# A change to a kernel

A Trainium2 kernel in Tile for eight cores. Each change is traced through the code before it is run; then its result is given, and at the end why.

## The inputs

From the reference program:

~~~python
D_MODEL = 1024
BATCH = 1
SEQ = 256
DEPTH = 2
D_MIX = D_MODEL
GLA_HEADS = 4
GLA_DV = 64
GLA_DK = GLA_DV // 2
GLA_GATE_RANK = 16
GLA_TAU = 16.0
GLA_CHUNK = 64
CONV_CH = D_MIX // 4
CONV_WIDTH = 31
SWA_Q_HEADS = 8
SWA_KV_HEADS = 2
SWA_HEAD_DIM = 64
SWA_WINDOW = 128
SWA_BLOCK = 128
D_FF = 2816
RMS_EPS = 1e-6
LN_EPS = 1e-5
kernel_name = "hybrid_gla_conformer_swa_macaron"
_drawn_inputs = setup_float32
def setup_float32(seed: int = 0) -> dict:
    key = jax.random.key(0)
    ks = jax.random.split(key, 16)
    f32 = jnp.float32
    d_in = sum(_in_proj_widths())
    nrm = lambda k, shape, scale: jax.random.normal(k, shape, f32) * scale
    return {
        "x": jax.random.normal(ks[0], (BATCH, SEQ, D_MODEL), f32),
        "norm_g": 1.0 + nrm(ks[1], (DEPTH, 6, D_MODEL), 0.05),
        "ffn_w_gate": nrm(ks[2], (DEPTH, 2, D_MODEL, D_FF), D_MODEL ** -0.5),
        "ffn_w_up": nrm(ks[3], (DEPTH, 2, D_MODEL, D_FF), D_MODEL ** -0.5),
        "ffn_w_down": nrm(ks[4], (DEPTH, 2, D_FF, D_MODEL), D_FF ** -0.5),
        "w_in": nrm(ks[5], (DEPTH, D_MODEL, d_in), D_MODEL ** -0.5),
        "gla_w_gate2": nrm(ks[6], (DEPTH, GLA_GATE_RANK, GLA_HEADS * GLA_DK), GLA_GATE_RANK ** -0.5),
        "gla_b_gate": nrm(ks[7], (DEPTH, GLA_HEADS * GLA_DK), 0.1),
        "gla_norm_g": 1.0 + nrm(ks[8], (DEPTH, GLA_HEADS, GLA_DV), 0.05),
        "conv_w": nrm(ks[9], (DEPTH, CONV_WIDTH, CONV_CH), CONV_WIDTH ** -0.5),
        "conv_b": nrm(ks[10], (DEPTH, CONV_CH), 0.02),
        "conv_ln_g": 1.0 + nrm(ks[11], (DEPTH, CONV_CH), 0.05),
        "conv_ln_b": nrm(ks[12], (DEPTH, CONV_CH), 0.02),
        "swa_sinks": nrm(ks[13], (DEPTH, SWA_Q_HEADS), 0.5),
        "w_out": nrm(ks[14], (DEPTH, D_MIX, D_MODEL), D_MIX ** -0.5),
    }
def setup_float32(seed=0):
    import zlib
    import numpy as np
    out = dict(_drawn_inputs(seed))
    spreads = {}
    factors = {'conv_ln_b': 4.034}
    for name, (base, spread) in spreads.items():
        noise = np.random.default_rng([zlib.crc32(name.encode()), seed]).standard_normal(out[name].shape)
        drawn = base * np.exp(spread * noise) if base else spread * noise
        out[name] = __import__('jax').numpy.asarray(drawn.astype(out[name].dtype))
    for name, factor in factors.items():
        out[name] = (out[name] * factor).astype(out[name].dtype)
    return out
def setup_inputs():
    return {k: jnp.asarray(v).astype(jnp.bfloat16) for k, v in setup_float32(0).items()}
~~~

## The kernel

This version passes the check below. Parts that the changes do not touch are left out, as marked.

~~~python
import numpy as np
import ml_dtypes
from concourse import mybir
import concourse.bass as bass
BF = mybir.dt.bfloat16
F32 = mybir.dt.float32
AF = mybir.ActivationFunctionType
OP = mybir.AluOpType
AX8 = ("core_a", "core_b", "hbm")
AX4 = ("core_a", "core_b")
G8 = [list(range(8))]
CH = [(0, 128), (128, 128), (256, 96)]
SYNC = mybir.DependencyInfo(mybir.DependencyClass.Sync, mybir.DependencyReason.DATA)
def input_shard_spec():
    return {
        "ffn_w_gate": (None, None, None, AX8),
        "ffn_w_up": (None, None, None, AX8),
        "ffn_w_down": (None, None, AX8, None),
        "gla_w_gate2": (None, None, AX4),
        "gla_b_gate": (None, AX4),
        "gla_norm_g": (None, AX4, "hbm"),
        "conv_w": (None, None, AX8),
        "conv_b": (None, AX8),
        "conv_ln_g": (None, AX8),
        "conv_ln_b": (None, AX8),
        "swa_sinks": (None, AX8),
    }
# ... lines 28 to 45 left out
    bias = np.stack([np.where(ok, (2.0 ** -(h + 1)) * dist, 1e30) for h in range(8)])
# ... lines 47 to 55 left out
class Op:
    bonus, dummy, cols, mode = 0.0, None, 0.0, None
    def __init__(self, eng, run, outs, ins, dur):
        self.eng, self.run, self.outs, self.ins, self.dur = eng, run, outs, ins, dur
def _is_ap(x):
    return hasattr(x, "tensor") and hasattr(x, "ap")
def _box(ap):
    d = ap.ap
    ps = max(d[0][0], 1)
    p0, f0 = divmod(ap.offset, ps)
    f1 = f0 + sum((n - 1) * st for st, n in d[1:]) + 1
    if "PSUM" in str(ap.space).upper() or ".PS" in str(ap.space).upper():
        return (ap.tensor.name, 0, 128, 0, 1 << 30)
    return (ap.tensor.name, p0, p0 + d[0][1], f0, f1)
def _free(ap):
    n = 1
    for _, c in ap.ap[1:]:
        n *= c
    return n
class Rec:
    def __init__(self, key, eng):
        self.key, self.e, self.idle = key, eng, None
    def __getattr__(self, name):
        fn = getattr(self.e, name)
        key = self.key
        def call(*a, **k):
# ... lines 82 to 85 left out
            if name == "tensor_tensor_reduce":
                outs.append(ins.pop())
            n = max(_free(x) for x in (outs[0], *ins)) if key != "PE" else _free(outs[0])
            fast = 1.0
            if key == "DVE":
                vs = [x for x in (*outs, *ins) if _free(x) > 1]
                flat = all(_box(x)[4] != 1 << 30 and x.ap[-1][0] == 1 for x in vs)
                half = all("16" in str(x.dtype) for x in vs)
                if flat and name in ("tensor_scalar", "tensor_copy"):
                    fast = 4.0 if half else 2.0
                elif flat and half and name == "tensor_tensor":
                    fast = 2.0
            wide = 0.05 if ins and _box(ins[0])[4] == 1 << 30 else 0.093
            dur = {"PE": max(0.028, n / 1950), "ACT": wide + n / 1200, "DVE": 0.065 + n / 960 / fast, "POOL": 0.3 + n * 0.0007}[key]
            if key == "ACT":
                dur += 0.093 * (("accum_out" in k) + any(_is_ap(k.get(x)) for x in ("scale", "bias")))
            if key == "PE" and "float32" in str(ins[0].dtype):
                dur *= 4
            op = Op(key, lambda: fn(*a, **k), [_box(x) for x in outs], [_box(x) for x in ins], dur)
            if key == "PE":
                op.cols = n * ins[0].shape[0] / 128
                up = lambda v: 32 if v <= 32 else 64 if v <= 64 else 128
                op.mode = (up(ins[0].shape[0]), up(aps[0].shape[0]), op.ins[0][1], op.outs[0][1])
            if key == "PE" and k.get("start") and len(aps[0].shape) == 2 and aps[0].shape[1] <= 128 and self.idle is not None:
                m, w = aps[0].shape
                op.fill = w
                op.dummy = lambda: fn(aps[0], lhsT=self.idle[:, 0:m], rhs=self.idle[:, 0:w], start=True, stop=True)
            return op
        return call
def urgent(g, p):
    r = None
    while True:
        try:
            it = g.send(r)
        except StopIteration as e:
            return e.value
        if isinstance(it, list):
            it[0].bonus = p
        elif hasattr(it, "eng"):
            it.bonus = p
        r = yield it
class Send:
    bonus = 0.0
    def __init__(self, run, dst, src, kind):
        self.run, self.eng, self.kind = run, "POOL", kind
        self.outs, self.ins, self.dur = [_box(dst)], [_box(src)], 0.06
class Load:
    eng, bonus, outs, ins = "SP", 0.0, (), ()
    def __init__(self, run, gap):
        self.run, self.gap = run, gap
class Sched:
    PHASE = 8.7
    LAT = {"PE": 0.2, "ACT": 0.145, "DVE": 0.13, "POOL": 0.15, "DMA": 0.0}
    def __init__(self):
        self.loads, self.last, self.busy = [], (-1.0, None), {}
        self.free = {"SP": 0.0, "PE": 0.0, "ACT": 0.0, "DVE": 0.0, "POOL": 0.0}
        self.w, self.r, self.alias = {}, {}, {}
        self.dma, self.mode = 0.0, None
    def _hits(self, table, box):
        for b, t, e in table.get(self.alias.get(box[0], box[0]), ()):
            if b[1] < box[2] and box[1] < b[2] and b[3] < box[4] and box[3] < b[4]:
                yield t, e
    def load(self, ap, dur, arrive=None):
        if arrive is None:
            self.free["SP"] += 0.45
            self.dma = max(self.dma, self.free["SP"] + 0.6) + dur
            arrive = self.dma + 0.9
        self.w.setdefault(_box(ap)[0], []).append((_box(ap), arrive, "DMA"))
    def ready(self, ops, eng):
        t = 0.0
        for op in ops:
            for b in op.ins:
                for end, e in self._hits(self.w, b):
                    if not (eng == "PE" and e == "PE"):
                        t = max(t, end + self.LAT[e])
            for b in op.outs:
                for table in (self.w, self.r):
                    for end, e in self._hits(table, b):
                        if e != eng:
                            t = max(t, end + self.LAT[e])
        return t
    def note(self, op, end, eng=None):
        eng = eng or op.eng
        for table, boxes in ((self.w, op.outs), (self.r, op.ins)):
            for b in boxes:
                q = table.setdefault(self.alias.get(b[0], b[0]), [])
                q[:] = [x for x in q if x[0] != b][-40:]
                q.append((b, end, eng))
    def start(self, item):
        ops = item if isinstance(item, list) else [item]
        e = ops[0].eng
        return max(self.ready(ops, e), self.free[e])
    def rate(self, t):
        return 1950 if self.busy.get(int((t + self.PHASE) / 3.4133) - 1, 0) >= 3060 else 1200
    def count(self, t, cols):
        k = int((t + self.PHASE) / 3.4133)
        self.busy[k] = self.busy.get(k, 0) + cols
    def emit(self, item, t):
        ops = item if isinstance(item, list) else [item]
        if ops[0].eng == "PE" and ops[0].dummy is not None:
            w, f = ops[0].fill, self.free["PE"] + 0.1
            while True:
                d = max(0.028, w / self.rate(f))
                if f + d > t - 0.25 - 0.1 * (t - self.free["PE"]):
                    break
                ops[0].dummy()
                self.count(f, w)
                f += d
        for op in ops:
            if isinstance(op, Send):
                self.free["POOL"] = t + op.dur
                go = t + 0.45
                d = 0.73 if op.kind else 0.37
                while self.loads and self.loads[0] <= go:
                    self.dma = max(self.dma, self.loads.pop(0)) + 0.55
                go = max(go, self.dma)
                op.run()
                self.dma = go + d
                self.note(op, go + d + 0.35, "DMA")
                res = None
            elif isinstance(op, Load):
                ap = op.run(self.last)
                if ap is not None:
                    self.loads.append(t + 1.3)
                    self.load(ap, 0, max(self.dma, t + 1.3) + 1.5)
                self.free["SP"] = t + op.gap
                res = None
            else:
                d = op.dur
                if op.eng == "PE":
                    if self.rate(t) < 1900:
                        d *= 1.62
                    if op.mode != self.mode:
                        d += 0.1
                        self.mode = op.mode
                    self.count(t, op.cols)
                t += d
                self.free[op.eng] = t
                res = op.run()
                if t > self.last[0]:
                    self.last = (t, res)
                self.note(op, t)
        return res
    def go(self, gens):
        live = [dict(g=g, item=None, kids=None, par=None, pr=i) for i, g in enumerate(gens)]
        for x in list(live):
            self.step(x, None, live)
        while live:
            best = None
            for x in live:
                if callable(x["item"]) and x["item"]():
                    self.step(x, None, live)
                    best = 0
                    break
                if x["item"] is None or callable(x["item"]):
                    continue
                st = self.start(x["item"])
                it = x["item"]
                k = (st - (it[0] if isinstance(it, list) else it).bonus, x["pr"])
                if best is None or k < best[0]:
                    best = (k, x)
            if best == 0:
                continue
            assert best is not None, "stuck"
            x = best[1]
            st = self.start(x["item"])
            self.step(x, self.emit(x["item"], st), live)
    def step(self, x, res, live):
        try:
            it = x["g"].send(res)
        except StopIteration:
            live.remove(x)
            p = x["par"]
            if p is not None:
                p["kids"] -= 1
                if p["kids"] == 0:
# ... lines 262 to 276 left out
def kernel(tc, ins, outs):
    nc = tc.nc
    V, A, P, T, S = nc.vector, nc.scalar, nc.gpsimd, nc.tensor, nc.sync
# ... lines 280 to 284 left out
    with (
        tc.sbuf_pool(name="wts", bufs=1) as wp,
        tc.sbuf_pool(name="tmp", bufs=2) as tp,
        tc.psum_pool(name="ps", bufs=1) as pp,
    ):
        turn = [0]
        def ps(shape, name):
            turn[0] += 1
            return pp.tile(shape, F32, name=name, tag=f"b{turn[0] % 2}{turn[0] // 2 % 4}", bufs=1)
        def tmp(shape, dt, name, bufs=2):
            return tp.tile(shape, dt, name=name, tag=name, bufs=bufs)
        sch = Sched()
        V_, A_, P_, T_ = Rec("DVE", V), Rec("ACT", A), Rec("POOL", P), Rec("PE", T)
        def ld(o, i, dur):
            S.dma_start(out=o, in_=i)
            sch.load(o, dur)
        A.preload_act_table_set("natural_log_exp_and_others")
        pid = S.partition_id()
        xn = [tp.tile([128, 1024], BF, name=f"xn{h}", tag=("xna", "xb2")[h], bufs=1) for h in range(2)]
        ld(xn[0][:], x_d[0, 0:128, :], 0.76)
        first = wp.tile([128, 192], BF, name="first")
        ld(first[:], first_d[:, :], 0.14)
        ld(xn[1][:], x_d[0, 128:256, :], 0.76)
        ident, eye4, selc = first[:, 0:128], first[:, 128:160], first[0:32, 160:192]
        ng = wp.tile([96, 128], BF, name="ng")
        A.dma_start(out=ng[:], in_=ins["norm_g"].rearrange("l i (c p) -> (l i c) p", p=128))
        wg, wu, wd, wd2 = {}, {}, {}, {}
        loads = {}
        def ffn_tiles(f):
            wg[f] = wp.tile([128, 8, 352], BF, name=f"wg{f}")
            wu[f] = wp.tile([128, 8, 352], BF, name=f"wu{f}")
            wd[f] = wp.tile([128, 2, 1024], BF, name=f"wd{f}")
            wd2[f] = wp.tile([96, 1024], BF, name=f"we{f}")
        def ffn_loads(f):
# ... lines 319 to 323 left out
            for k in range(0, 8, 2):
                r.append((wg[f][:, k:k + 2, :], gd[:, k:k + 2, :]))
                r.append((wu[f][:, k:k + 2, :], ud[:, k:k + 2, :]))
            for c in range(2):
                r.append((wd[f][:, c, :], dd[128 * c:128 * c + 128, :]))
            r.append((wd2[f][:], dd[256:352, :]))
            return r
        for f in range(2):
            ffn_tiles(f)
# ... lines 333 to 335 left out
        for n, (o, i) in enumerate(ffn_loads(0)):
            ld(o, i, 0.55 if n < 8 else 0.75)
        xo = wp.tile([32, 1024], BF, name="xo")
        for h in range(2):
            ld(xo[16 * h:16 * h + 16, :], x_d[0, bass.ds(pid * 16 + 128 * h, 16), :], 0.1)
        wm, wr, wn, wo = [], [], [], []
        for l in range(2):
            wm.append(wp.tile([128, 8, 176], BF, name=f"wm{l}"))
            wr.append(wp.tile([128, 8, 4, 4, 32], BF, name=f"wr{l}"))
            wn.append(wp.tile([128, 8, 160], BF, name=f"wn{l}"))
            wo.append(wp.tile([128, 1024], BF, name=f"wo{l}"))
        def mix_loads(l):
            wi = ins["w_in"][l].rearrange("(k p) f -> p k f", p=128)
            h, q = pid // 2, pid // 4
            seg = lambda off, n: wi[:, :, bass.ds(off, n)]
            r = [
                (wm[l][:, :, 160:176], wi[:, :, 768:784]),
                (wm[l][:, :, 128:160], seg(pid * 32 + 512, 32)),
                (wr[l][:, :, 1, 0, :], seg(pid * 32 + 1040, 32)),
                (wr[l][:, :, 0, 0, :], seg(pid * 32 + 784, 32)),
                (wr[l][:, :, 2, 0, :], seg(h * 32 + 128, 32)),
                (wr[l][:, :, 3, 0, :], seg(h * 32, 32)),
                (wm[l][:, :, 0:64], seg(pid * 64 + 1296, 64)),
                (wm[l][:, :, 64:128], seg(q * 64 + 1808, 64)),
                (wn[l][:, :, 0:64], seg(q * 64 + 1936, 64)),
                (wn[l][:, :, 64:96], seg(pid * 32 + 256, 32)),
                (wn[l][:, :, 96:128], seg(h * 128 + 288 - pid * 32, 32)),
            ]
            wod = ins["w_out"][l]
            r.append((wo[l][0:32, :], wod[bass.ds(pid * 32, 32), :]))
            r.append((wo[l][32:64, :], wod[bass.ds(pid * 32 + 256, 32), :]))
            r.append((wo[l][64:128, :], wod[bass.ds(pid * 64 + 512, 64), :]))
            return r
        def mix_fix(l, P=P):
            r = []
            for j in (1, 0, 2, 3):
                r.append(P.tensor_copy(wr[l][:, :, j, 1:4, :], wr[l][:, :, j, 0:1, :].broadcast_to([128, 8, 3, 32])))
            r.append(P.tensor_copy(wn[l][:, :, 128:160], wr[l][:, :, 2, 0, :]))
            return r
        cst = wp.tile([128, 1792], BF, name="cst")
        tk, tqb, tsuf, cmask = cst[:, 0:1024], cst[:, 1024:1280], cst[:, 1280:1408], cst[:, 1408:1536]
        grp, off = cst[:, 1536:1664], cst[:, 1664:1792]
        swb = wp.tile([128, 256], BF, name="swb")
        cw = wp.tile([32, 2, 32], BF, name="cw")
        V.memset(cw[:], 0.0)
        P.dma_start(out=cw[0:31, :, :], in_=ins["conv_w"].rearrange("l w c -> w l c"))
        pvb = wp.tile([64, 8], BF, name="pvb")
        P.dma_start(out=pvb[0:32, 0:2], in_=ins["gla_norm_g"].rearrange("l a p -> p (l a)"))
        P.dma_start(out=pvb[32:64, 2:4], in_=ins["conv_b"].rearrange("l p -> p l"))
        P.dma_start(out=pvb[32:64, 4:6], in_=ins["conv_ln_g"].rearrange("l p -> p l"))
        P.dma_start(out=pvb[32:64, 6:8], in_=ins["conv_ln_b"].rearrange("l p -> p l"))
        snb = wp.tile([128, 2], BF, name="snb")
        P.dma_start(out=snb[:], in_=ins["swa_sinks"].rearrange("l a -> (l a)").partition_broadcast(128))
        g2 = wp.tile([128, 2, 32], BF, name="g2")
        P.dma_start(out=g2[32:48, :, :], in_=ins["gla_w_gate2"].rearrange("l k f -> k l f"))
        P.dma_start(out=g2[48:49, :, :], in_=ins["gla_b_gate"].rearrange("l f -> (l f)").rearrange("(a l f) -> a l f", a=1, l=2))
        ld(swb[:], bias_d[bass.ds(pid, 1)].rearrange("a p f -> (a p) f"), 0.2)
        ld(cst[:], cst_d[:, :], 1.4)
        ones = wp.tile([128, 128], BF, name="ones")
        V.memset(ones[:], 1.0 / 1024)
        one1 = wp.tile([128, 32], BF, name="one1")
        V.memset(one1[:], 1.0)
        o64 = wp.tile([64, 32], BF, name="o64")
        V.memset(o64[:], 1.0 / 64)
        onf = wp.tile([128, 32], F32, name="onf")
        V.memset(onf[:], 1.0 / 4096)
        eps6 = wp.tile([128, 1], F32, name="eps6")
        V.memset(eps6[:], 1e-6)
        eps5 = wp.tile([128, 1], F32, name="eps5")
        V.memset(eps5[:], 1e-5)
        gl = []
        for h in range(2):
            gl.append(wp.tile([128, 128], BF, name=f"gl{h}"))
            P.memset(gl[h][32:64, :], 1.0)
        U = []
        for l in range(2):
            U.append(wp.tile([128, 288], BF, name=f"U{l}"))
            P.memset(U[l][:], 0.0)
        gn = wp.tile([128, 12, 8], F32, name="gn")
        xr = [wp.tile([128, 8, 16], F32, name=f"xr{h}") for h in range(2)]
        h0 = [wp.tile([128, 8, 128], BF, name=f"h0{h}") for h in range(2)]
        pv = wp.tile([64, 8], F32, name="pv")
        sn = wp.tile([128, 2], F32, name="sn")
        nb = wp.tile([64, 4], F32, name="nb")
        V.memset(nb[0:32, :], 0.0)
        fft = [[wp.tile([128, 257], F32, name=f"ff{l}{h}") for h in range(2)] for l in range(2)]
        wkt = [wp.tile([64, 256], BF, name=f"kt{l}") for l in range(2)]
        dg = [wp.tile([128, 8, 32], BF, name=f"dg{l}") for l in range(2)]
        hT = {}
        def bc(g, n):
            return g.unsqueeze(2).broadcast_to([128, 8, n])
        r1 = [wp.tile([128, 8, 128], BF, name=f"ra{i}") for i in range(12)]
        r2 = [wp.tile([128, 8, 128], BF, name=f"rb{i}") for i in range(10)]
        rs = [wp.tile([128, 256], F32, name=f"rs{i}") for i in range(4)]
        fin = [wp.tile([128, 1024], BF, name=f"fin{i}") for i in range(2)]
# ... lines 431 to 438 left out
        ) as cc:
            sem = iter(cc.sems)
            def loader():
                def run(last):
                    if sent[0] >= 39 and done[0] < 2 or sent[0] >= 50 and done[1] < 2:
                        return None
                    o, i = queue.pop(0)
                    d = S.dma_start(out=o, in_=i)
                    tc.add_manual_dep(d.ins, last[1].ins.name, SYNC, reason="paced")
                    sent[0] += 1
                    return o
                while queue:
                    k = sent[0]
                    yield Load(run, 0.6 if k < 14 else 1.4)
                    if sent[0] > k and sent[0] in nfix:
                        for op in mix_fix(nfix[sent[0]], P_):
                            yield op
                        fixed.append(1)
            def exch(dst, src, big=True, **kw):
                def run():
                    s = next(sem)
                    inc = cc.remote_dma_broadcast_einops(dst, src, remote_sem=s, **kw)
                    cc.wait_inc(s, inc, acquire=[dst])
                return Send(run, dst, src, big)
            def half(h):
                fl = set()
                need = lambda k: (lambda: k in fl)
                def tmp(shape, dt, name, bufs=1):
                    t = tp.tile(shape, dt, name=name, tag=f"{name}{h}", bufs=bufs)
                    sch.alias[_box(t[:])[0]] = f"{name}{h}"
                    return t
                def ps(i, shape, name):
                    t = pp.tile(shape, F32, name=name, tag=f"b{h}{i}", bufs=1)
                    sch.alias[_box(t[:])[0]] = f"b{h}{i}"
                    return t
                def sigm(t, shape, name, rows=slice(None)):
                    e = tmp(shape, F32, name)
                    yield A_.activation(e[rows], t, AF.Exp, scale=-1.0)
                    yield A_.activation(e[rows], e[rows], AF.Ln, bias=1.0)
                    yield A_.activation(e[rows], e[rows], AF.Exp, scale=-1.0)
                    return e
                def rsqrt(out, in_, name, eps=eps6):
                    n, p0 = in_.shape[-1], in_.shape[0]
                    t = tmp([128, n], F32, name)
                    yield A_.activation(t[0:p0], in_, AF.Ln, bias=eps[0:p0, 0:1])
                    yield A_.activation(out, t[0:p0], AF.Exp, scale=-0.5)
                def push(da, db, dst):
                    snd = tmp([128, 8, 8, 16], BF, "snd")
                    yield A_.activation(snd[:, :, 0:4, :].rearrange("p s c t -> p c s t"),
                                        da[:].rearrange("p c (s t) -> p c s t", t=16), AF.Copy)
                    yield V_.tensor_copy(snd[:, :, 4:6, :].rearrange("p s c t -> p c s t"),
                                         db[:, 0:2].rearrange("p c (s t) -> p c s t", t=16))
                    yield A_.activation(snd[:, :, 6:8, :].rearrange("p s c t -> p c s t"),
                                        db[:, 2:4].rearrange("p c (s t) -> p c s t", t=16), AF.Copy)
                    yield exch(dst[:], snd[:].rearrange("p s c t -> p s (c t)"), rearrange="R P S F -> S P R F")
                def ffn(f, dst):
# ... lines 495 to 498 left out
                    G = {}
                    def pe():
                        for nm, w, bs in (("g", wg[f], (0, 1)), ("u", wu[f], (2, 3))):
                            for i, cs in enumerate(((0, 1), (2,))):
                                p_ = G[nm, i] = ps(bs[i], [128, 2, 128], nm)
                                for c in cs:
                                    o, m = CH[c]
                                    yield [T_.matmul(p_[0:m, c - cs[0], :], lhsT=w[:, k, o:o + m], rhs=rhs(k), start=k == 0, stop=k == 7) for k in range(8)]
                                fl.add((nm, i))
                    def sil(i, cs):
                        n, m = len(cs), slice(0, CH[cs[-1]][1])
                        yield need(("g", i))
                        t = tmp([128, n, 128], F32, f"ft{i}")
                        yield V_.tensor_scalar(t[m], G["g", i][m, 0:n], -40.0, None, OP.max)
                        s_ = yield from sigm(t[m], [128, n, 128], f"ff{i}", m)
                        yield V_.tensor_tensor(t[m], t[m], s_[m], OP.mult)
                        yield need(("u", i))
                        yield V_.tensor_tensor(act[m, cs[0]:cs[-1] + 1, :], t[m], G["u", i][m, 0:n], OP.mult)
                        fl.add(("a", i))
                    def down():
                        yield need(("a", 0))
                        D = [ps(0, [128, 4, 128], "da"), None]
                        mm = lambda c, j: T_.matmul(
                            D[c // 4][:, c % 4, :],
                            lhsT=wd[f][:, j, 128 * c:128 * c + 128] if j < 2 else wd2[f][:, 128 * c:128 * c + 128],
                            rhs=act[0:CH[j][1], j, :], start=j == 0, stop=j == 2)
                        yield need(("a", 1))
                        yield [mm(c, j) for c in range(4) for j in range(3)]
                        D[1] = ps(1, [128, 4, 128], "db")
                        yield [mm(c, j) for c in range(4, 8) for j in range(3)]
                        G["d"] = D
# ... lines 530 to 532 left out
                def post(src, gi, last, dst):
# ... lines 534 to 571 left out
                    v = dst[:].rearrange("p r (c t) -> p r c t", t=16)
                    hT[h] = lambda k: v[:, :, k, :]
                    hT[h, "r"] = v
                def mixer(l, dst, rst):
                    fl.clear()
                    yield lambda: len(fixed) > l and setup
                    rhs, src = hT[h], hT[h, "r"]
                    lo, t0 = 256 - 128 * (h + 1), 128 * h
                    c32 = slice(32, 64)
                    oc = tmp([128, 128], BF, "oc")
                    zc, zz = tmp([64, 128], F32, "zc"), tmp([64, 128], F32, "zz")
                    G = {}
                    def proj(p_, w):
                        return [T_.matmul(p_, lhsT=w(k), rhs=rhs(k), start=k == 0, stop=k == 7) for k in range(8)]
                    rp = lambda j: (lambda k: wr[l][:, k, j].rearrange("p a b -> p (a b)"))
                    def pe():
                        pga = ps(2, [128, 256], "pga")
                        G["pg"], G["pa"] = pga[:, 0:128], pga[:, 128:256]
                        yield proj(G["pa"], rp(0))
                        yield proj(G["pg"], rp(1))
                        fl.add("pg")
                        pzz = ps(0, [128, 160], "pz")
                        G["pz"], G["z"] = pzz[0:48, 0:128], pzz[:, 128:160]
                        yield proj(G["pz"], lambda k: wm[l][:, k, 128:176])
                        fl.add("pz")
                        pkq = ps(1, [128, 256], "pkq")
                        G["pk"], G["pq"] = pkq[:, 0:128], pkq[:, 128:256]
                        yield proj(G["pk"], rp(2))
                        yield proj(G["pq"], rp(3))
                        fl.add("pk")
                        p1n = ps(3, [128, 288], "p1")
                        G["p1"], G["pn"] = p1n[:, 0:128], p1n[:, 128:288]
                        yield proj(G["p1"], lambda k: wm[l][:, k, 0:128])
                        yield need("hc")
                        yield [T_.matmul(G["pn"], lhsT=G["hc"][:, k].rearrange("p r t -> p (r t)"), rhs=wn[l][:, k, :], start=k == 0, stop=k == 7) for k in range(8)]
                        fl.add("pn")
                    def hcopy():
                        hc = G["hc"] = tmp([128, 8, 8, 16], BF, "hc")
                        yield P_.tensor_copy(hc[:], src.rearrange("p r c t -> p c r t"))
                        fl.add("hc")
                    def gate():
                        yield need("pz")
                        z, pz = G["z"], G["pz"]
                        yield V_.tensor_copy(gl[h][32:48, :], pz[32:48, :])
                        yield T_.matmul(z, lhsT=gl[h][32:49, :], rhs=g2[32:49, l, :], start=True, stop=True)
                        az = tmp([128, 32], F32, "az")
                        yield A_.activation(az[:], z, AF.Abs)
                        yield A_.activation(az[:], az[:], AF.Exp, scale=-1.0)
                        yield A_.activation(az[:], az[:], AF.Ln, bias=1.0)
                        gz = tmp([128, 32], F32, "gz")
                        yield V_.scalar_tensor_tensor(gz[:], z, 0.0, az[:], OP.min, OP.subtract)
                        gb = tmp([128, 4, 32], BF, "gb")
                        G["gb"] = gb
                        yield V_.tensor_scalar(gb[:], gz[:].unsqueeze(1).broadcast_to([128, 4, 32]), -76.8, None, OP.max)
                        yield V_.tensor_scalar(zc[0:32], pz[0:32, :], -40.0, None, OP.max)
                        dk = ps(0, [128, 512], "dk")
                        yield [T_.matmul(dk[32 * s:32 * s + 32, 0:256], lhsT=gb[:, 0, :], rhs=tk[:, 256 * s:256 * s + 256], start=True, stop=True) for s in range(4)] + [
                            T_.matmul(dk[:, 256:512], lhsT=gb[:].rearrange("p a b -> p (a b)"), rhs=tqb, start=True, stop=False),
                            T_.matmul(dk[:, 256:384], lhsT=grp, rhs=off, start=False, stop=True)]
                        ek = tmp([128, 512], F32, "ek")
                        yield A_.activation(ek[:], dk[:], AF.Exp)
                        yield need("pk")
                        kk = tmp([128, 2, 128], BF, "kk")
                        yield V_.tensor_tensor(kk[:], ek[:, 0:256].rearrange("p (a t) -> p a t", a=2), G["pk"].unsqueeze(1).broadcast_to([128, 2, 128]), OP.mult)
                        qq = tmp([128, 2, 128], BF, "qq")
                        yield V_.scalar_tensor_tensor(qq[:], ek[:, 256:512].rearrange("p (a t) -> p a t", a=2), 32 ** -0.5,
                                                      G["pq"].unsqueeze(1).broadcast_to([128, 2, 128]), OP.mult, OP.mult)
                        ato = ps(1, [128, 384], "at")
                        at, og, om = ato[:, 0:128], ato[0:64, 128:256], ato[0:32, 256:384]
                        ev = lambda v, a: v.rearrange("p (i a t) -> p i a t", a=2, t=16)[:, :, a, :]
                        yield [T_.matmul(ev(at, a), lhsT=kk[:, a, :], rhs=ev(qq[:, 0, :], a), start=True, stop=True) for a in range(2)]
                        atb = tmp([128, 128], BF, "atb")
                        yield V_.tensor_tensor(atb[:], at, cmask, OP.mult)
                        yield need("nt")
                        nt = nat[h, l]
                        if h == 1:
                            yield lambda: l in st_
                        yield [T_.matmul(og, lhsT=nt[:, 64:128], rhs=atb[:], start=True, stop=h == 0)] + (
                            [T_.matmul(og, lhsT=st_[l][:], rhs=qq[0:32, 1, :], start=False, stop=True)] if h else [])
                        osq = tmp([64, 128], BF, "osq")
                        yield A_.activation(osq[:], og, AF.Square)
                        yield T_.matmul(om, lhsT=o64[:], rhs=osq[:], start=True, stop=True)
                        orr = tmp([32, 128], F32, "orr")
                        ou = tmp([32, 128], F32, "ou")
                        yield V_.scalar_tensor_tensor(ou[:], og[0:32, :], pv[0:32, l:l + 1], zc[0:32], OP.mult, OP.mult)
                        yield from rsqrt(orr[:], om, "lo")
                        yield P_.tensor_tensor(zz[0:32, :], ou[:], orr[:], OP.mult)
                        fl.add("oc0")
                    def state():
                        yield need("lm")
                        yield need("oc0")
                        gb, nt = G["gb"], nat[h, l]
                        sus = ps(2, [128, 96], "su")
                        su, sp_ = sus[:, 0:32], sus[0:32, 32:96]
                        yield T_.matmul(su, lhsT=tsuf, rhs=gb[:, 0, :], start=True, stop=True)
                        es = tmp([128, 32], F32, "es")
                        yield A_.activation(es[:], su, AF.Exp)
                        kh = tmp([128, 32], BF, "kh")
                        yield V_.tensor_tensor(kh[:], es[:], nt[:, 128:160], OP.mult)
                        yield T_.matmul(sp_, lhsT=kh[:], rhs=nt[:, 64:128], start=True, stop=True)
                        stt = tmp([32, 64], BF, "stt")
                        yield V_.tensor_copy(stt[:], sp_)
                        st_[l] = stt
                    def conv():
                        yield need("pg")
                        tg = tmp([128, 128], F32, "tg")
                        yield V_.tensor_scalar(tg[:], G["pg"], -40.0, None, OP.max)
                        tg = yield from sigm(tg[:], [128, 128], "cg")
                        for s in range(3):
                            q = slice(32 * s, 32 * s + 32)
                            yield V_.tensor_tensor(U[l][q, t0 + 30 - s:t0 + 158 - s], tg[q, :], G["pa"][q, :], OP.mult)
                            if s == 0:
                                yield A_.activation(U[l][96:128, t0 + 27:t0 + 155], U[l][0:32, t0 + 30:t0 + 158], AF.Copy)
                        ucol[h, l] = 1
                        if h == 1:
                            yield lambda: (0, l) in ucol
                        ysp = ps(2, [128, 384], "y")
                        y, sp = ysp[:, 0:128], ysp[0:16, 128:384]
                        yield [T_.matmul(y[32:64, :], lhsT=dg[l][:, g, :], rhs=U[l][:, t0 + 4 * g:t0 + 4 * g + 128], start=g == 0, stop=g == 7) for g in range(8)]
                        yy = tmp([64, 2, 128], BF, "yy")
                        yf = tmp([64, 128], F32, "yf")
                        yield V_.tensor_scalar(yy[c32, 0, :], y[c32, :], pv[c32, 2 + l:3 + l], None, OP.add)
                        yield A_.activation(yy[c32, 1, :], y[c32, :], AF.Square, bias=pv[c32, 2 + l:3 + l])
                        yield V_.tensor_scalar(yf[c32], y[c32, :], pv[c32, 2 + l:3 + l], None, OP.add)
                        yield T_.matmul(sp, lhsT=one1[c32, 0:16], rhs=yy[c32].rearrange("p a t -> p (a t)"), start=True, stop=True)
                        sts = tmp([16, 256], F32, "sts")
                        e = yield V_.tensor_copy(sts[:], sp)
                        yield exch(rst[:], sts[:], big=False, repeat="R p f -> S (R p) f")
                        lm = ps(2, [128, 256], "lm")
                        yield T_.matmul(lm[32:64, :], lhsT=onf[:], rhs=rst[:], start=True, stop=True)
                        mq = tmp([64, 128], F32, "mq")
                        yield A_.activation(mq[c32], lm[c32, 0:128], AF.Square)
                        dl = tmp([64, 128], F32, "dl")
                        yield V_.tensor_tensor(dl[c32], yf[c32], lm[c32, 0:128], OP.subtract)
                        vr = tmp([64, 128], F32, "vr")
                        yield V_.tensor_tensor(vr[c32], lm[c32, 128:256], mq[c32], OP.subtract)
                        yield V_.tensor_scalar(vr[c32], vr[c32], 0.0, None, OP.max)
                        yield A_.activation(vr[c32], vr[c32], AF.Ln, bias=eps5[c32, 0:1])
                        fl.add("lm")
                        rl = tmp([64, 128], F32, "rl")
                        yield A_.activation(rl[c32], vr[c32], AF.Exp, scale=-0.5)
                        dg_ = tmp([64, 128], F32, "dg_")
                        yield V_.scalar_tensor_tensor(dg_[c32], dl[c32], pv[c32, 4 + l:5 + l], rl[c32], OP.mult, OP.mult)
                        yield V_.tensor_scalar(zc[c32], dg_[c32], nb[c32, 2 + l:3 + l], None, OP.max)
                        yield P_.tensor_scalar(zz[c32], dg_[c32], pv[c32, 6 + l:7 + l], None, OP.add)
                        yield need("oc0")
                        e = tmp([64, 128], F32, "ce")
                        yield A_.activation(e[:], zc[:], AF.Exp, scale=-1.0, bias=nb[:, l:l + 1])
                        yield A_.activation(e[:], e[:], AF.Ln, bias=1.0)
                        yield A_.activation(e[:], e[:], AF.Exp, scale=-1.0)
                        yield V_.tensor_tensor(oc[0:64, :], zz[:], e[:], OP.mult)
                    def swa():
                        yield need("pn")
                        qT = tmp([64, 128], BF, "qT")
                        yield A_.activation(qT[:], G["p1"][0:64, :], AF.Copy, scale=-0.125)
# ... lines 727 to 760 left out
                def first_norm():
# ... lines 762 to 775 left out
                    D = [ps(0, [128, 4, 128], "da"), ps(1, [128, 4, 128], "db")]
# ... lines 777 to 784 left out
                def own_x():
                    xps = ps(3, [128, 8, 16], "xps")
                    yield [T_.matmul(xps[:, c, :], lhsT=xo[:, 128 * c:128 * c + 128], rhs=ident[0:32, 16 * h:16 * h + 16], start=True, stop=True) for c in range(8)]
                    yield V_.tensor_copy(xr[h][:], xps[:])
                    if h == 0:
                        for i in (1, 5, 7, 11):
                            yield V_.tensor_scalar(gn[:, i, :], gn[:, i, :], 0.5, None, OP.mult)
# ... lines 792 to 805 left out
                for s in range(6):
# ... lines 807 to 818 left out
                    X = urgent(post(b1, 6 * l + 2 * j + 1, s == 5, r2[2 * s + h] if s < 5 else None), 0.4)
# ... lines 820 to 824 left out
            E = mybir.EngineType
# ... lines 826 to 828 left out
~~~

## The check

Each version is built for the chip and then run in the instruction-level simulator with its race detector on. The run must end, and the outputs must be finite and agree with the reference within bounds. A version can fail by a data race, a semaphore race, a deadlock, NaN or inf, wrong values, a read of memory that it has not written, or a refusal by the build. The simulator fills memory that was never written with NaN and refuses most reads of bytes that still belong to an earlier tile. Tile gives a tile its slot at its first write; tiles of one tag take their slots in the order in which the code first writes them, while other ready work may be reordered; a deadlock over slots is found when the kernel is built.

## Change 1, to the kernel above

~~~diff
--- before.py
+++ after.py
@@ -10,6 +10,7 @@
 AX4 = ("core_a", "core_b")
 G8 = [list(range(8))]
 CH = [(0, 128), (128, 128), (256, 96)]
+PREF = {}
 SYNC = mybir.DependencyInfo(mybir.DependencyClass.Sync, mybir.DependencyReason.DATA)
 def input_shard_spec():
     return {
@@ -101,6 +102,8 @@
                 dur += 0.093 * (("accum_out" in k) + any(_is_ap(k.get(x)) for x in ("scale", "bias")))
             if key == "PE" and "float32" in str(ins[0].dtype):
                 dur *= 4
+            if key == "DVE":
+                dur += 0.065 * any(_is_ap(x) and _free(x) == 1 and n > 1 for x in (*a[2:], *k.values()))
             op = Op(key, lambda: fn(*a, **k), [_box(x) for x in outs], [_box(x) for x in ins], dur)
             if key == "PE":
                 op.cols = n * ins[0].shape[0] / 128
@@ -139,8 +142,8 @@
     def __init__(self):
         self.loads, self.last, self.busy = [], (-1.0, None), {}
         self.free = {"SP": 0.0, "PE": 0.0, "ACT": 0.0, "DVE": 0.0, "POOL": 0.0}
-        self.w, self.r, self.alias = {}, {}, {}
-        self.dma, self.mode = 0.0, None
+        self.w, self.r, self.alias, self.label = {}, {}, {}, {}
+        self.dma, self.mode, self.warm = 0.0, None, 0.0
     def _hits(self, table, box):
         for b, t, e in table.get(self.alias.get(box[0], box[0]), ()):
             if b[1] < box[2] and box[1] < b[2] and b[3] < box[4] and box[3] < b[4]:
@@ -158,6 +161,10 @@
                 for end, e in self._hits(self.w, b):
                     if not (eng == "PE" and e == "PE"):
                         t = max(t, end + self.LAT[e])
+                if b[4] == 1 << 30:
+                    for end, e in self._hits(self.r, b):
+                        if e != eng:
+                            t = max(t, end + self.LAT[e])
             for b in op.outs:
                 for table in (self.w, self.r):
                     for end, e in self._hits(table, b):
@@ -171,6 +178,11 @@
                 q = table.setdefault(self.alias.get(b[0], b[0]), [])
                 q[:] = [x for x in q if x[0] != b][-40:]
                 q.append((b, end, eng))
+    def pref(self, op):
+        if not op.outs:
+            return 0.0
+        nm = op.outs[0][0]
+        return PREF.get(self.label.get(nm, nm), 0.0)
     def start(self, item):
         ops = item if isinstance(item, list) else [item]
         e = ops[0].eng
@@ -183,7 +195,7 @@
     def emit(self, item, t):
         ops = item if isinstance(item, list) else [item]
         if ops[0].eng == "PE" and ops[0].dummy is not None:
-            w, f = ops[0].fill, self.free["PE"] + 0.1
+            w, f = ops[0].fill, max(self.free["PE"] + 0.1, self.warm)
             while True:
                 d = max(0.028, w / self.rate(f))
                 if f + d > t - 0.25 - 0.1 * (t - self.free["PE"]):
@@ -241,7 +253,8 @@
                     continue
                 st = self.start(x["item"])
                 it = x["item"]
-                k = (st - (it[0] if isinstance(it, list) else it).bonus, x["pr"])
+                op = it[0] if isinstance(it, list) else it
+                k = (st - op.bonus - self.pref(op), x["pr"])
                 if best is None or k < best[0]:
                     best = (k, x)
             if best == 0:
@@ -298,16 +311,18 @@
         def ld(o, i, dur):
             S.dma_start(out=o, in_=i)
             sch.load(o, dur)
+        ng = wp.tile([96, 128], BF, name="ng")
+        A.dma_start(out=ng[:], in_=ins["norm_g"].rearrange("l i (c p) -> (l i c) p", p=128))
+        sch.load(ng[:], 0, 4.0)
         A.preload_act_table_set("natural_log_exp_and_others")
         pid = S.partition_id()
         xn = [tp.tile([128, 1024], BF, name=f"xn{h}", tag=("xna", "xb2")[h], bufs=1) for h in range(2)]
         ld(xn[0][:], x_d[0, 0:128, :], 0.76)
         first = wp.tile([128, 192], BF, name="first")
         ld(first[:], first_d[:, :], 0.14)
+        sch.warm = sch.dma + 1.0
         ld(xn[1][:], x_d[0, 128:256, :], 0.76)
         ident, eye4, selc = first[:, 0:128], first[:, 128:160], first[0:32, 160:192]
-        ng = wp.tile([96, 128], BF, name="ng")
-        A.dma_start(out=ng[:], in_=ins["norm_g"].rearrange("l i (c p) -> (l i c) p", p=128))
         wg, wu, wd, wd2 = {}, {}, {}, {}
         loads = {}
         def ffn_tiles(f):
@@ -338,10 +353,11 @@
         xo = wp.tile([32, 1024], BF, name="xo")
         for h in range(2):
             ld(xo[16 * h:16 * h + 16, :], x_d[0, bass.ds(pid * 16 + 128 * h, 16), :], 0.1)
-        wm, wr, wn, wo = [], [], [], []
+        wa, wm, wr, wn, wo = [], [], [], [], []
         for l in range(2):
-            wm.append(wp.tile([128, 8, 176], BF, name=f"wm{l}"))
-            wr.append(wp.tile([128, 8, 4, 4, 32], BF, name=f"wr{l}"))
+            wa.append(wp.tile([128, 8, 112], BF, name=f"wa{l}"))
+            wm.append(wp.tile([128, 8, 128], BF, name=f"wm{l}"))
+            wr.append(wp.tile([128, 8, 2, 4, 32], BF, name=f"wr{l}"))
             wn.append(wp.tile([128, 8, 160], BF, name=f"wn{l}"))
             wo.append(wp.tile([128, 1024], BF, name=f"wo{l}"))
         def mix_loads(l):
@@ -349,12 +365,12 @@
             h, q = pid // 2, pid // 4
             seg = lambda off, n: wi[:, :, bass.ds(off, n)]
             r = [
-                (wm[l][:, :, 160:176], wi[:, :, 768:784]),
-                (wm[l][:, :, 128:160], seg(pid * 32 + 512, 32)),
-                (wr[l][:, :, 1, 0, :], seg(pid * 32 + 1040, 32)),
-                (wr[l][:, :, 0, 0, :], seg(pid * 32 + 784, 32)),
-                (wr[l][:, :, 2, 0, :], seg(h * 32 + 128, 32)),
-                (wr[l][:, :, 3, 0, :], seg(h * 32, 32)),
+                (wr[l][:, :, 0, 0, :], seg(h * 32 + 128, 32)),
+                (wr[l][:, :, 1, 0, :], seg(h * 32, 32)),
+                (wa[l][:, :, 96:112], wi[:, :, 768:784]),
+                (wa[l][:, :, 64:96], seg(pid * 32 + 512, 32)),
+                (wa[l][:, :, 32:64], seg(pid * 32 + 1040, 32)),
+                (wa[l][:, :, 0:32], seg(pid * 32 + 784, 32)),
                 (wm[l][:, :, 0:64], seg(pid * 64 + 1296, 64)),
                 (wm[l][:, :, 64:128], seg(q * 64 + 1808, 64)),
                 (wn[l][:, :, 0:64], seg(q * 64 + 1936, 64)),
@@ -368,9 +384,9 @@
             return r
         def mix_fix(l, P=P):
             r = []
-            for j in (1, 0, 2, 3):
+            for j in range(2):
                 r.append(P.tensor_copy(wr[l][:, :, j, 1:4, :], wr[l][:, :, j, 0:1, :].broadcast_to([128, 8, 3, 32])))
-            r.append(P.tensor_copy(wn[l][:, :, 128:160], wr[l][:, :, 2, 0, :]))
+            r.append(P.tensor_copy(wn[l][:, :, 128:160], wr[l][:, :, 0, 0, :]))
             return r
         cst = wp.tile([128, 1792], BF, name="cst")
         tk, tqb, tsuf, cmask = cst[:, 0:1024], cst[:, 1024:1280], cst[:, 1280:1408], cst[:, 1408:1536]
@@ -465,11 +481,12 @@
                 need = lambda k: (lambda: k in fl)
                 def tmp(shape, dt, name, bufs=1):
                     t = tp.tile(shape, dt, name=name, tag=f"{name}{h}", bufs=bufs)
-                    sch.alias[_box(t[:])[0]] = f"{name}{h}"
+                    sch.alias[_box(t[:])[0]] = sch.label[_box(t[:])[0]] = f"{name}{h}"
                     return t
                 def ps(i, shape, name):
                     t = pp.tile(shape, F32, name=name, tag=f"b{h}{i}", bufs=1)
                     sch.alias[_box(t[:])[0]] = f"b{h}{i}"
+                    sch.label[_box(t[:])[0]] = f"{name}{h}"
                     return t
                 def sigm(t, shape, name, rows=slice(None)):
                     e = tmp(shape, F32, name)
@@ -585,19 +602,14 @@
                         return [T_.matmul(p_, lhsT=w(k), rhs=rhs(k), start=k == 0, stop=k == 7) for k in range(8)]
                     rp = lambda j: (lambda k: wr[l][:, k, j].rearrange("p a b -> p (a b)"))
                     def pe():
-                        pga = ps(2, [128, 256], "pga")
-                        G["pg"], G["pa"] = pga[:, 0:128], pga[:, 128:256]
-                        yield proj(G["pa"], rp(0))
-                        yield proj(G["pg"], rp(1))
+                        pga = ps(2, [128, 128], "pga")
+                        G["pa"], G["pg"], G["pr"], G["pl"] = pga[0:32], pga[32:64], pga[64:96], pga[96:112]
+                        yield proj(pga[0:112, :], lambda k: wa[l][:, k, :])
                         fl.add("pg")
-                        pzz = ps(0, [128, 160], "pz")
-                        G["pz"], G["z"] = pzz[0:48, 0:128], pzz[:, 128:160]
-                        yield proj(G["pz"], lambda k: wm[l][:, k, 128:176])
-                        fl.add("pz")
                         pkq = ps(1, [128, 256], "pkq")
                         G["pk"], G["pq"] = pkq[:, 0:128], pkq[:, 128:256]
-                        yield proj(G["pk"], rp(2))
-                        yield proj(G["pq"], rp(3))
+                        yield proj(G["pk"], rp(0))
+                        yield proj(G["pq"], rp(1))
                         fl.add("pk")
                         p1n = ps(3, [128, 288], "p1")
                         G["p1"], G["pn"] = p1n[:, 0:128], p1n[:, 128:288]
@@ -610,10 +622,11 @@
                         yield P_.tensor_copy(hc[:], src.rearrange("p r c t -> p c r t"))
                         fl.add("hc")
                     def gate():
-                        yield need("pz")
-                        z, pz = G["z"], G["pz"]
-                        yield V_.tensor_copy(gl[h][32:48, :], pz[32:48, :])
+                        yield need("pg")
+                        z = ps(0, [128, 32], "z")[:]
+                        yield V_.tensor_copy(gl[h][32:48, :], G["pl"])
                         yield T_.matmul(z, lhsT=gl[h][32:49, :], rhs=g2[32:49, l, :], start=True, stop=True)
+                        yield V_.tensor_scalar(zc[0:32], G["pr"], -40.0, None, OP.max)
                         az = tmp([128, 32], F32, "az")
                         yield A_.activation(az[:], z, AF.Abs)
                         yield A_.activation(az[:], az[:], AF.Exp, scale=-1.0)
@@ -623,7 +636,6 @@
                         gb = tmp([128, 4, 32], BF, "gb")
                         G["gb"] = gb
                         yield V_.tensor_scalar(gb[:], gz[:].unsqueeze(1).broadcast_to([128, 4, 32]), -76.8, None, OP.max)
-                        yield V_.tensor_scalar(zc[0:32], pz[0:32, :], -40.0, None, OP.max)
                         dk = ps(0, [128, 512], "dk")
                         yield [T_.matmul(dk[32 * s:32 * s + 32, 0:256], lhsT=gb[:, 0, :], rhs=tk[:, 256 * s:256 * s + 256], start=True, stop=True) for s in range(4)] + [
                             T_.matmul(dk[:, 256:512], lhsT=gb[:].rearrange("p a b -> p (a b)"), rhs=tqb, start=True, stop=False),
@@ -674,12 +686,12 @@
                         st_[l] = stt
                     def conv():
                         yield need("pg")
-                        tg = tmp([128, 128], F32, "tg")
+                        tg = tmp([32, 128], F32, "tg")
                         yield V_.tensor_scalar(tg[:], G["pg"], -40.0, None, OP.max)
-                        tg = yield from sigm(tg[:], [128, 128], "cg")
+                        tg = yield from sigm(tg[:], [32, 128], "cg")
                         for s in range(3):
                             q = slice(32 * s, 32 * s + 32)
-                            yield V_.tensor_tensor(U[l][q, t0 + 30 - s:t0 + 158 - s], tg[q, :], G["pa"][q, :], OP.mult)
+                            yield V_.tensor_tensor(U[l][q, t0 + 30 - s:t0 + 158 - s], tg[:], G["pa"], OP.mult)
                             if s == 0:
                                 yield A_.activation(U[l][96:128, t0 + 27:t0 + 155], U[l][0:32, t0 + 30:t0 + 158], AF.Copy)
                         ucol[h, l] = 1
@@ -690,9 +702,9 @@
                         yield [T_.matmul(y[32:64, :], lhsT=dg[l][:, g, :], rhs=U[l][:, t0 + 4 * g:t0 + 4 * g + 128], start=g == 0, stop=g == 7) for g in range(8)]
                         yy = tmp([64, 2, 128], BF, "yy")
                         yf = tmp([64, 128], F32, "yf")
-                        yield V_.tensor_scalar(yy[c32, 0, :], y[c32, :], pv[c32, 2 + l:3 + l], None, OP.add)
-                        yield A_.activation(yy[c32, 1, :], y[c32, :], AF.Square, bias=pv[c32, 2 + l:3 + l])
                         yield V_.tensor_scalar(yf[c32], y[c32, :], pv[c32, 2 + l:3 + l], None, OP.add)
+                        yield A_.activation(yy[c32, 1, :], yf[c32], AF.Square)
+                        yield V_.tensor_copy(yy[c32, 0, :], yf[c32])
                         yield T_.matmul(sp, lhsT=one1[c32, 0:16], rhs=yy[c32].rearrange("p a t -> p (a t)"), start=True, stop=True)
                         sts = tmp([16, 256], F32, "sts")
                         e = yield V_.tensor_copy(sts[:], sp)
@@ -701,12 +713,12 @@
                         yield T_.matmul(lm[32:64, :], lhsT=onf[:], rhs=rst[:], start=True, stop=True)
                         mq = tmp([64, 128], F32, "mq")
                         yield A_.activation(mq[c32], lm[c32, 0:128], AF.Square)
-                        dl = tmp([64, 128], F32, "dl")
-                        yield V_.tensor_tensor(dl[c32], yf[c32], lm[c32, 0:128], OP.subtract)
                         vr = tmp([64, 128], F32, "vr")
                         yield V_.tensor_tensor(vr[c32], lm[c32, 128:256], mq[c32], OP.subtract)
                         yield V_.tensor_scalar(vr[c32], vr[c32], 0.0, None, OP.max)
                         yield A_.activation(vr[c32], vr[c32], AF.Ln, bias=eps5[c32, 0:1])
+                        dl = tmp([64, 128], F32, "dl")
+                        yield V_.tensor_tensor(dl[c32], yf[c32], lm[c32, 0:128], OP.subtract)
                         fl.add("lm")
                         rl = tmp([64, 128], F32, "rl")
                         yield A_.activation(rl[c32], vr[c32], AF.Exp, scale=-0.5)
~~~

### Trace

1. The diff, hunk by hunk.
 - `PREF = {}` is a new module table, empty.
 - `Rec.call` gets a DVE cost term for one-element AP operands.
 - `Sched.__init__` gains `label` and `warm`; `ready` makes PSUM reads wait in the model for other engines' reads; `pref` is new; `emit` bounds the first dummy time by `warm`; `go` subtracts `pref` in its key.
 - `ng` and its load on the ACT queue move to the front, with `sch.load(ng[:], 0, 4.0)`; `sch.warm` is set after `first`.
 - New `wa[l]` is [128, 8, 112]; `wm` shrinks to 128 columns, `wr` to 2 groups. `mix_loads` is reordered and `mix_fix` does two groups.
 - `tmp` and `ps` of `half` fill `label`.
 - `pe()`: one projection into `pga` (bank tag `b{h}2`) replaces three; the `pz` tile on `b{h}0` goes.
 - `gate`: `z` becomes its own tile on `b{h}0`; `pl` and `pr` are read from `pga`; the `zc` write moves up.
 - `conv`: `tg` has 32 partitions; the U products use partitions 0 to 31; `yf` comes first and feeds the Square and the copy; `dl` moves below `vr`.

2. Scheduler hunks. Could the Python raise? `pref` returns 0.0 for `Load`, whose outs are `()`. Every other item has a box name, and `PREF.get` returns 0.0, so the key equals the old one. In the cost term `_is_ap(x)` guards `_free(x)`, and `n` is set above. `sch.load` with an `arrive` skips the SP arithmetic and appends a box. These hunks change modelled times, hence the order of emission and the number of dummies. Every core runs the same emission, so `next(sem)` still pairs the same exchange on all of them. Closed.

3. `warm`. Before: dummies start at `free + 0.1`; now not before `sch.dma + 1.0`. If `warm` exceeds `t`, `f + d > t - ...` breaks on the first test, so the loop ends with no dummy. No extra memory is named. A dummy for the new `pga` list uses `aps[0].shape` = (112, 128): `idle[:, 0:112]` and `idle[:, 0:128]`, inside what the old 128 x 128 output already needed. For `z` it is (128, 32), as before. A dummy writes with start and stop, and the real group then starts with `start=k == 0`, which per the Trainium skill's PSUM page overwrites, so no dummy sum survives.

4. `ng`. Its tile and DMA stand before any use; `wp` and `ins` exist there. Tile orders readers behind the DMA. Closed.

5. Weight columns, by content.
 - `wa` 0:32 gets offset `pid*32+784`, formerly `wr` group 0, feeding `pa`.
 - 32:64 gets `pid*32+1040`, formerly group 1, feeding `pg`.
 - 64:96 gets `pid*32+512`, formerly `wm` 128:160, that is `pz[0:32]`.
 - 96:112 gets 768:784, formerly `wm` 160:176, that is `pz[32:48]`.

 The output partition is the weight column, so `pga[0:32]`, `[32:64]`, `[64:96]`, `[96:112]` carry pa, pg, pr, pl as named. All 112 columns of `wa` are loaded; partitions 112 to 127 of `pga` are never read. `wr` group 0 now holds the keys (`h*32+128`), group 1 the queries, and `rp(0)`, `rp(1)` feed `pk`, `pq`. `wn[...128:160]` copies group 0, the keys, which was group 2. Values match.

6. Is `wa` loaded before the mixer's matmuls are emitted? The mixer waits `len(fixed) > l`, and `fixed` grows after `mix_fix` at a count in `nfix`, whose definition is left out. The old `mix_fix` read all four `wr` groups, entries 2 to 5 of the list, so the count covers at least six entries. Now `wr` occupies 0 and 1 and `wa` 2 to 5: the same six. Entries 6 onward kept their positions. The list still has 14 entries, so 39 and 50 count the same loads. Closed.

7. Bank `b{h}2`. Old readers of `pga` were only in `conv`, ahead of `y`. Now `gate` reads `pl` and `pr` as well. Could `y` take the slot while `pr` is unread, or lock up? The `y` matmul needs U, behind one DVE op, three ACT ops and three DVE products. `gate` does the `pl` copy, one `z` matmul, then the `zc` write. Suppose nevertheless that `y` is emitted first: its slot waits for the release of `pga`, which waits for the `pr` read. That read needs only `pga` and `zc`, neither produced by anything behind `y`. There is no cycle, and ready work may pass the blocked `y`. No bytes of `pga` are lost either, since release depends on all its accessors.

8. Later tiles on that tag: `lm`, then `su`. `state` waits `need("lm")`. The moved `dl` reads `lm[c32, 0:128]`; is it now after the flag? The order is `vr` subtract, `vr` max, `vr` Ln, `dl`, then `fl.add("lm")`. All three readers of `lm` (`mq`, `vr`, `dl`) are emitted before `su` may be. That line closes it.

9. Bank `b{h}0`. `z` is first written by its matmul after the `pl` copy. Its readers are Abs and the `gz` op; `gb` comes from `gz`, and `dk` matmuls read `gb`. So the first write of `dk` depends on work after both reads of `z`, and the slot passes from `z` to `dk` without a cycle. The tiles of `swa` are left out; its start is behind `pn`, and nothing printed puts a reader of a bank-0 tile behind it.

10. Operand legality. Each U product has `tg[:]` in SBUF at partition 0 and `pa` in PSUM at partition 0: one PSUM input, one SBUF input, so the two-SBUF-inputs quadrant hazard does not arise. Outputs start at 0, 32, 64; free width 128 on both sides: for s = 0, `t0+30:t0+158`; s = 1, `t0+29:t0+157`; s = 2, `t0+28:t0+156`. The old replicated rows held the same numbers. U rows 96:128 still come from rows 0:32 after the s = 0 write. `pl` moves 16 rows from 96 to `gl[32:48]`; row 48 keeps its 1.0. `pr` moves 64 to 0. All starts are multiples of 32 with matching counts.

11. `conv` statistics. `yf` = y + bias is fp32; the Square of `yf` equals the former Square with bias, and the bf16 copy rounds the same sum. `yy` rows 32:64 are written before the `sp` matmul reads them. `sp` starts in quadrant 0, `y` is in quadrant 1, so `first_mm` there does not touch `y`'s bits.

12. Space. Per layer and partition `wa` adds 1792 bytes, `wm` loses 768 and `wr` loses 4096: a net saving. PSUM keeps its tags, each tile within one bank.

13. Weighing. No fault follows from the printed lines. The riskiest new access is the read of `pr` and `pl` from `pga` by `gate` while `conv` heads for `y` on the same bank; it is closed because `V_.tensor_scalar(zc[0:32], G["pr"], ...)` needs nothing that `y` produces, so the release of `pga` always comes. The uncertainty left is the bank use in the unseen `swa`. The forecast is a pass.

Verdict before the run: it passes the check (chance of passing: 86 in 100).

### Result

The version deadlocked.

~~~text
concourse.bass_interp.DeadlockException: Deadlock detected!
Tile y_944 (needed by I-952, InstMatmult from kernel.py::107) is waiting for a slot of tag 'b12' of pool 'ps' (bufs=1); all of that tag's slots are held by pga_777.
If the tiles on a line above must be live at the same time, raise bufs= for their tag or give some of them another tag.
Core 0, ins I-953, InstMatmult from kernel.py::107 deadlocked waiting for instruction I-952, InstMatmult from kernel.py::107 to start in instruction I-953
Core 0, ins I-954, InstMatmult from kernel.py::107 deadlocked waiting for instruction I-953, InstMatmult from kernel.py::107 to start in instruction I-954
Core 0, ins I-966, InstDMACopy from kernel.py::462 deadlocked waiting for instruction I-959, InstMatmult from kernel.py::107 to complete in instruction I-966
Core 0, ins I-973, InstMatmult from kernel.py::107 deadlocked waiting for instruction I-959, InstMatmult from concourse/kern
~~~

## Trying a fix

Step 7 named the right pair: `y_944` wants the only slot of tag 'b12', held by `pga_777`. Its escape, that ready work passes the blocked `y`, failed. `gate` emits the `pr` read only after the `z` matmul, while `conv` has no wait for it, so I-952 can be emitted first; likely DVE work behind `y` then stands before that read.

~~~diff
--- before.py
+++ after.py
@@ -628,4 +628,5 @@
                         yield T_.matmul(z, lhsT=gl[h][32:49, :], rhs=g2[32:49, l, :], start=True, stop=True)
                         yield V_.tensor_scalar(zc[0:32], G["pr"], -40.0, None, OP.max)
+                        fl.add("pr")
                         az = tmp([128, 32], F32, "az")
                         yield A_.activation(az[:], z, AF.Abs)
@@ -698,4 +699,5 @@
                         if h == 1:
                             yield lambda: (0, l) in ucol
+                        yield need("pr")
                         ysp = ps(2, [128, 384], "y")
                         y, sp = ysp[:, 0:128], ysp[0:16, 128:384]
~~~

The flag is set after both reads by `gate`, and the readers in `conv` already precede `y`, so every access to `pga` is emitted before its successor's first write. `gate` needs only `pg` up to there and nothing from `conv`, so the new wait cannot stick. `fl.clear()` resets it for each layer. No tile or count changes. The remaining risk is another order fault, for instance between `z` on bank tag 0 and the left-out `swa`. Chance of passing: 84 in 100.

The patched version passed the check.

The pass confirms that `y` was emitted ahead of a `gate` read; it does not show what held that read up. The DVE queue was a guess, and the patched version was not run on a chip. The patch cures the order. It gives up emitting `y` ahead of the `z` matmul, which the flag also covers although the `pr` read does not need it.

## Why change 1 failed

The deciding rule is about slots: Tile gives a tile its slot at its first write, and a `bufs=1` slot passes on only when every access to the tile before it is done; if one of those accesses is held in order behind work that waits for the blocked write, neither can go. With `bufs=1` the next tile waits until all accessors of the one before are done, and work emitted after a blocked instruction may not be able to pass it. Before the change only `conv` read `pga`, and its own sequence put those reads before `y`.

On a chip. The build stops while the instructions are being ordered, so no program exists and nothing reaches a chip.

The trace in hindsight. Step 7 went wrong. It posed the right question, "Could `y` take the slot while `pr` is unread, or lock up?", and closed it with data dependences only. The message shows the DMA copy I-966 and the matmul I-973 waiting for I-959, a matmul issued after the blocked I-952, so work emitted after a blocked instruction cannot be assumed to pass it.

The printed code showed the gap: `conv` had `need("pg")` and no flag from `gate` ahead of `y`, while `gate` emits a matmul into `z` between its two reads of `pga`. Step 7's count of operations ahead of each was a guess at timing and not a guard. It was also short: the `AF.Copy` into `U[l][96:128, ...]` is a fourth ACT op ahead of `y`.

Step 13 repeated the error, naming this very access as riskiest and citing a line that closes nothing. Step 2 noted that changed costs alter the order of emission but drew nothing from it for shared tags.

To carry over. When a change gives a `bufs=1` tile a reader in a second generator, check that something, such as a flag, has that reader emitted before the next tile's first write on the tag. Absence of a data cycle is not enough, because instructions emitted after the blocked one may wait for it as well.
